# A change to a kernel

A Trainium2 kernel in Tile. Each change is traced through the code before it is run; then its result is given, and at the end why.

## The inputs

From the reference program:

~~~python
D_MODEL = 1024
BATCH = 1
SEQ = 2048
DEPTH = 1
HEAD_DIM = 64
CONV_WIDTH = D_MODEL // 2
CONV_GROUPS = CONV_WIDTH // HEAD_DIM
CONV_K = 3
LRU_WIDTH = D_MODEL
LRU_HEADS = LRU_WIDTH // HEAD_DIM
LRU_CONV_K = 4
LRU_C = 8.0
MIX_WIDTH = CONV_WIDTH + LRU_WIDTH
IN_COLS = 3 * CONV_WIDTH + 2 * LRU_WIDTH
D_FF = 4 * D_MODEL
EPS = 1e-6
kernel_name = "hymba_style_shortconv_rglru_block"
_drawn_inputs = setup_inputs
def setup_inputs(seed: int = 0) -> dict:
    key = jax.random.key(seed)
    ks = jax.random.split(key, 20)
    L = DEPTH
    nrm = jax.random.normal
    x = nrm(ks[0], (BATCH, SEQ, D_MODEL), jnp.float32)
    norm_mix_g = 1.0 + 0.02 * nrm(ks[1], (L, D_MODEL), jnp.float32)
    w_in = nrm(ks[2], (L, D_MODEL, IN_COLS), jnp.float32) * D_MODEL ** -0.5
    conv_w = nrm(ks[3], (L, CONV_K, CONV_WIDTH), jnp.float32) * CONV_K ** -0.5
    rnn_conv_w = nrm(ks[4], (L, LRU_CONV_K, LRU_WIDTH), jnp.float32) * LRU_CONV_K ** -0.5
    rnn_conv_b = 0.01 * nrm(ks[5], (L, LRU_WIDTH), jnp.float32)
    w_a = nrm(ks[6], (L, LRU_HEADS, HEAD_DIM, HEAD_DIM), jnp.float32) * HEAD_DIM ** -0.5
    b_a = 0.01 * nrm(ks[7], (L, LRU_WIDTH), jnp.float32)
    w_x = nrm(ks[8], (L, LRU_HEADS, HEAD_DIM, HEAD_DIM), jnp.float32) * HEAD_DIM ** -0.5
    b_x = 0.01 * nrm(ks[9], (L, LRU_WIDTH), jnp.float32)
    a_c = jax.random.uniform(ks[10], (L, LRU_WIDTH), jnp.float32, 0.9, 0.999)
    s = a_c ** (1.0 / LRU_C)
    lru_lambda = jnp.log(s) - jnp.log1p(-s)
    g_norm_conv = 1.0 + 0.02 * nrm(ks[11], (L, CONV_WIDTH), jnp.float32)
    g_norm_rnn = 1.0 + 0.02 * nrm(ks[12], (L, LRU_WIDTH), jnp.float32)
    w_out = nrm(ks[13], (L, MIX_WIDTH, D_MODEL), jnp.float32) * MIX_WIDTH ** -0.5
    norm_mlp_g = 1.0 + 0.02 * nrm(ks[14], (L, D_MODEL), jnp.float32)
    w_mlp_in = nrm(ks[15], (L, D_MODEL, D_FF), jnp.float32) * D_MODEL ** -0.5
    w_mlp_out = nrm(ks[16], (L, D_FF, D_MODEL), jnp.float32) * D_FF ** -0.5
    final_norm_g = 1.0 + 0.02 * nrm(ks[17], (D_MODEL,), jnp.float32)
    return {"x": x, "norm_mix_g": norm_mix_g, "w_in": w_in, "conv_w": conv_w,
            "rnn_conv_w": rnn_conv_w, "rnn_conv_b": rnn_conv_b,
            "w_a": w_a, "b_a": b_a, "w_x": w_x, "b_x": b_x,
            "lru_lambda": lru_lambda, "g_norm_conv": g_norm_conv,
            "g_norm_rnn": g_norm_rnn, "w_out": w_out, "norm_mlp_g": norm_mlp_g,
            "w_mlp_in": w_mlp_in, "w_mlp_out": w_mlp_out,
            "final_norm_g": final_norm_g}
def setup_inputs(seed=0):
    import zlib
    import numpy as np
    out = dict(_drawn_inputs(seed))
    spreads = {}
    factors = {'b_a': 28.086,
     'b_x': 21.869,
     'g_norm_conv': 82.129,
     'g_norm_rnn': 62.939,
     'norm_mlp_g': 13.776,
     'final_norm_g': 23.358}
    for name, (base, spread) in spreads.items():
        noise = np.random.default_rng([zlib.crc32(name.encode()), seed]).standard_normal(out[name].shape)
        drawn = base * np.exp(spread * noise) if base else spread * noise
        out[name] = __import__('jax').numpy.asarray(drawn.astype(out[name].dtype))
    for name, factor in factors.items():
        out[name] = (out[name] * factor).astype(out[name].dtype)
    return out
~~~

## The kernel

This version passes the check below.

~~~python
from contextlib import ExitStack
import concourse.bass as bass
import concourse.tile as tile
from concourse import mybir
from concourse._compat import with_exitstack
from concourse.masks import make_identity
F32 = mybir.dt.float32
F32R = mybir.dt.float32r
AF = mybir.ActivationFunctionType
ALU = mybir.AluOpType
MUL, ADD, SUB, MAX = ALU.mult, ALU.add, ALU.subtract, ALU.max
P = 128
SEQ = 2048
D = 1024
KD = D // P
TB = 512
NB = SEQ // TB
NT = TB // P
NLRU = 8
NCONV = 4
COL_B, COL_C, COL_V, COL_X, COL_G = 0, 512, 1024, 1536, 2560
DFF = 4096
NS = DFF // 512
EPS = 1e-6
SLOTS = 42
WSLOTS = 14
AHEAD = 2
OUT_AHEAD = 2
LEAD = 6
XLOAD = 13
XNORM = 14
ZPOOL = True
ROWS = [
    ("conv_w", 12),
    ("rnn_conv_w", 32),
    ("rnn_conv_b", 8),
    ("b_a", 8),
    ("b_x", 8),
    ("lru_lambda", 8),
    ("g_norm_conv", 4),
    ("g_norm_rnn", 8),
]
@with_exitstack
def block_kernel(
    ctx: ExitStack,
    tc: tile.TileContext,
    x,
    norm_mix_g,
    w_in,
    conv_w,
    rnn_conv_w,
    rnn_conv_b,
    w_a,
    b_a,
    w_x,
    b_x,
    lru_lambda,
    g_norm_conv,
    g_norm_rnn,
    w_out,
    norm_mlp_g,
    w_mlp_in,
    w_mlp_out,
    final_norm_g,
    out,
):
    nc = tc.nc
    V = nc.vector
    x = x[0]
    w_in = w_in[0]
    w_out = w_out[0]
    w1 = w_mlp_in[0]
    w2 = w_mlp_out[0]
    outf = out[0]
    cp = ctx.enter_context(tc.tile_pool(name="cp", bufs=1))
    hp = ctx.enter_context(tc.tile_pool(name="hp", bufs=2))
    tp = ctx.enter_context(tc.tile_pool(name="tp", bufs=SLOTS - WSLOTS))
    wp = ctx.enter_context(tc.tile_pool(name="wp", bufs=WSLOTS))
    sp = ctx.enter_context(tc.tile_pool(name="sp", bufs=4))
    psp = ctx.enter_context(
        tc.tile_pool(name="psp", bufs=4, space=bass.MemoryType.PSUM)
    )
    def temp(name, shape=(P, 2, TB), dt=F32):
        return tp.tile(list(shape), dt, tag="t", name=name)
    def wtile(name, shape, dt=F32):
        return wp.tile(list(shape), dt, tag="w", name=name)
    def psum(name, shape=(P, 2, TB)):
        return psp.tile(list(shape), F32, tag="ps", name=name)
    def small(name):
        return sp.tile([P, NT], F32, tag=name, name=name)
    def src_col(w, col):
        v = w[:, col : col + 256].rearrange("(k p) c -> p k c", p=P)
        return [v[:, 0:4, :], v[:, 4:8, :]], (P, 4, 256)
    def src_row(w, row):
        v = w[row : row + 256, :].rearrange("(j p) n -> p j n", p=P)
        return [v[:, 0:1, :], v[:, 1:2, :]], (P, 1, D)
    def src_quad(w, row):
        v = w[row : row + 512, :].rearrange("(h j p) n -> p h j n", p=P, j=2)
        return [
            v[:, i, :, 512 * c : 512 * c + 512] for i in range(2) for c in range(2)
        ], (P, 2, 512)
    units = []
    for b in range(NB):
        for pr in range(4):
            units.append(("x%d" % pr, src_col(w_in, COL_X + 256 * pr)))
            units.append(("g%d" % pr, src_col(w_in, COL_G + 256 * pr)))
        for pr in range(2):
            for nm, col in (("c", COL_C), ("v", COL_V), ("b", COL_B)):
                units.append((nm + str(pr), src_col(w_in, col + 256 * pr)))
        for pr in range(4):
            units.append(("oB%d" % pr, src_row(w_out, 512 + 256 * pr)))
        for pr in range(2):
            units.append(("oA%d" % pr, src_row(w_out, 256 * pr)))
        for g in range(2 * NS):
            units.append(("m%d" % g, src_col(w1, 256 * g)))
        for j in range(2):
            units.append(("r%d" % j, src_row(w2, DFF - 512 + 256 * j)))
    raws = {}
    splits = {}
    cursor = [0]
    def load_tiles(srcs, shape, name, new):
        tiles = []
        for s in srcs:
            r = new(name, shape)
            nc.sync.dma_start(r, s)
            tiles.append(r)
        return tiles
    def split_into(hi, lo, src, lo_engine=None):
        nc.scalar.copy(hi, src)
        (lo_engine or V).tensor_tensor(lo, src, hi.bitcast(F32), SUB)
    def load_unit(u):
        if u < len(units) and u not in raws and u not in splits:
            raws[u] = load_tiles(*units[u][1], "raw", wtile)
    def split_unit(u, lo_engine=None):
        if u >= len(units) or u in splits:
            return
        load_unit(u)
        shape = units[u][1][1]
        his, los = [], []
        for r in raws.pop(u):
            hi = wtile("w_hi", shape, F32R)
            lo = wtile("w_lo", shape, F32R)
            split_into(hi, lo, r, lo_engine)
            his.append(hi)
            los.append(lo)
        splits[u] = (his, los)
    def take(nm, ahead=AHEAD, lo_engine=None):
        u = cursor[0]
        assert units[u][0] == nm, (units[u][0], nm)
        cursor[0] += 1
        for v in range(u + 1, u + ahead + 1):
            load_unit(v)
        if ahead:
            load_unit(u + ahead + 1)
        for v in range(u + 1, u + ahead + 1):
            split_unit(v, lo_engine)
        return splits.pop(u)
    def passes(s, m):
        return [(s[0], m[0]), (s[0], m[1]), (s[1], m[0])]
    def mm_cols(ps, w, h, j, lo=0, hi=TB, ks=range(KD)):
        for k in ks:
            pl = passes(w, h)
            for i, (ws, hs) in enumerate(pl):
                nc.tensor.matmul(
                    ps[:, j, lo:hi],
                    ws[k // 4][:, k % 4, j * P : (j + 1) * P],
                    hs[:, k, lo:hi],
                    start=k == 0 and i == 0,
                    stop=k == KD - 1 and i == len(pl) - 1,
                )
    def col_unit(nm, h, ahead=AHEAD):
        w = take(nm, ahead)
        ps = psum("ps_" + nm[0])
        for ks in (range(4), range(4, KD)):
            for j in range(2):
                mm_cols(ps, w, h, j, ks=ks)
        return ps
    def mm_rows(ps, y, w, j, t, first, final):
        pl = passes(y, w)
        for i, (ys, ws) in enumerate(pl):
            for half in range(2):
                nc.tensor.matmul(
                    ps[:, half, :],
                    ys[:, j, t * P : (t + 1) * P],
                    ws[j][:, 0, half * 512 : (half + 1) * 512],
                    start=first and i == 0,
                    stop=final and i == len(pl) - 1,
                )
    ident = cp.tile([P, P], F32, name="ident")
    make_identity(nc, ident)
    ones = cp.tile([P, 1], F32, name="ones")
    nc.gpsimd.memset(ones, 1.0)
    xt = {}
    def load_x(b, ths=(0, 1)):
        for th in ths:
            for dh in range(2):
                r = temp("x")
                r0 = b * TB + th * 256
                nc.sync.dma_start(
                    r,
                    x[r0 : r0 + 256, dh * 512 : dh * 512 + 512].rearrange(
                        "(t p) d -> p t d", p=P
                    ),
                )
                xt[b, th, dh] = r
    def x_half(b, t, dh):
        return xt[b, t // 2, dh][:, t % 2, :]
    def gain(src):
        g = temp("gain", (P, D))
        nc.sync.dma_start(g, src[None, :].broadcast_to([P, D]))
        return g
    def load_gates():
        res = []
        for src in (w_a, w_x):
            r = temp("gate_raw", (P, NLRU, P))
            nc.gpsimd.memset(r, 0.0)
            sv = src[0].rearrange("(c e) i j -> e i c j", e=2)
            for e in range(2):
                nc.sync.dma_start(
                    r[64 * e : 64 * e + 64, :, 64 * e : 64 * e + 64], sv[e]
                )
            hi = temp("gate_hi", (P, NLRU, P), F32R)
            lo = temp("gate_lo", (P, NLRU, P), F32R)
            split_into(hi, lo, r, nc.gpsimd)
            res.append((hi, lo))
        return res
    load_x(0, (0,))
    gmix = gain(norm_mix_g[0])
    load_unit(0)
    load_x(0, (1,))
    load_unit(1)
    warm = cp.tile([P, 1], F32, name="warm")
    nc.scalar.activation(warm, ones, AF.Sqrt)
    nrows = sum(n for _, n in ROWS)
    prow = temp("prow", (P, P))
    srcs = dict(
        conv_w=conv_w[0].rearrange("k (c q) -> (k c) q", q=P),
        rnn_conv_w=rnn_conv_w[0].rearrange("k (c q) -> (k c) q", q=P),
        rnn_conv_b=rnn_conv_b.rearrange("o (c q) -> (o c) q", q=P),
        b_a=b_a.rearrange("o (c q) -> (o c) q", q=P),
        b_x=b_x.rearrange("o (c q) -> (o c) q", q=P),
        lru_lambda=lru_lambda.rearrange("o (c q) -> (o c) q", q=P),
        g_norm_conv=g_norm_conv.rearrange("o (c q) -> (o c) q", q=P),
        g_norm_rnn=g_norm_rnn.rearrange("o (c q) -> (o c) q", q=P),
    )
    off = {}
    o = 0
    for nm, n in ROWS:
        nc.sync.dma_start(prow[o : o + n, :], srcs[nm])
        off[nm] = o
        o += n
    def rstd_of(dst, v, n):
        a = small("rs_a")[:, :n]
        s = small("rs_s")[:, :n]
        q = small("rs_q")[:, :n]
        V.tensor_scalar(a, v, 1.0 / D, EPS, MUL, ADD)
        root = nc.scalar.activation(s, a, AF.Sqrt)
        V.reciprocal(s, s)
        if n == 1:
            V.scalar_tensor_tensor(q, s, a, s, MUL, MUL)
        else:
            V.tensor_mul(q, s, s)
            V.tensor_mul(q, q, a)
        V.tensor_scalar(q, q, -0.5, 1.5, MUL, ADD)
        V.tensor_mul(dst, s, q)
        return root.ins
    junk = [cp.tile([P, TB], F32, name="junk")] * 2
    HALF = [slice(0, 512), slice(512, D)]
    def norm_tile(b, t, g, spread=False):
        ss = small("ss")
        rs = small("rs")[:, 0:1]
        if spread:
            sq = junk
            xs = [x_half(b, t, i) for i in range(2)]
        else:
            xs = temp("xs")
            xs = [xs[:, i, :] for i in range(2)]
            sq = xs
        for i in range(2):
            nc.scalar.activation(
                sq[i], x_half(b, t, i), AF.Square, accum_out=ss[:, i : i + 1]
            )
        V.tensor_add(ss[:, 0:1], ss[:, 0:1], ss[:, 1:2])
        root = rstd_of(rs, ss[:, 0:1], 1)
        if spread:
            for i, sl in enumerate(HALF):
                nc.scalar.activation(xs[i], xs[i], AF.Copy, scale=rs)
                nc.gpsimd.tensor_tensor(xs[i], xs[i], g[:, sl], MUL)
            return xs, root
        for i, sl in enumerate(HALF):
            V.scalar_tensor_tensor(xs[i], x_half(b, t, i), rs, g[:, sl], MUL, MUL)
        return xs, root
    def new_h():
        return (
            hp.tile([P, KD, TB], F32R, tag="h", name="h_hi"),
            hp.tile([P, KD, TB], F32R, tag="h", name="h_lo"),
        )
    def to_h(xs, h, t, parts=1):
        ps = psum("tps", (P, KD, P))
        for k in range(KD):
            nc.tensor.transpose(ps[:, k, :], xs[k // 4][:, k % 4 * P : (k % 4 + 1) * P], ident)
        sl = slice(t * P, (t + 1) * P)
        w = KD // parts
        for i in range(parts):
            ks = slice(i * w, (i + 1) * w)
            hi = nc.scalar.copy(h[0][:, ks, sl], ps[:, ks, :])
            lo = V.tensor_sub(h[1][:, ks, sl], ps[:, ks, :], h[0][:, ks, sl].bitcast(F32))
        return hi.ins, lo.ins
    start_x = psum("start_x")
    with tc.manual_schedule(
        engines={nc.scalar.engine, nc.vector.engine, nc.tensor.engine}
    ):
        h = new_h()
        x01 = [norm_tile(0, t, gmix)[0] for t in range(2)]
        for t in range(2):
            to_h(x01[t], h, t)
        split_unit(0)
        w = take("x0", ahead=0)
        for j in range(2):
            mm_cols(start_x, w, h, j, 0, 256)
        x23 = [norm_tile(0, t, gmix)[0] for t in range(2, NT)]
        for t in range(2, NT):
            to_h(x23[t - 2], h, t)
        for j in range(2):
            mm_cols(start_x, w, h, j, 256, TB)
        split_unit(1)
    gates = load_gates()
    split_unit(2, nc.gpsimd)
    prm = cp.tile([P, nrows], F32, name="prm")
    pps = psum("pps", (P, P))
    nc.tensor.transpose(pps[:, :nrows], prow[:nrows, :], ident[:nrows, :nrows])
    V.tensor_copy(prm, pps[:, :nrows])
    def par(nm, i):
        return prm[:, off[nm] + i : off[nm] + i + 1]
    lam = prm[:, off["lru_lambda"] : off["lru_lambda"] + 8]
    L8 = [P, NLRU]
    l_neg = cp.tile(L8, F32, name="l_neg")
    l_abs = cp.tile(L8, F32, name="l_abs")
    l_u = cp.tile(L8, F32, name="l_u")
    l_d = cp.tile(L8, F32, name="l_d")
    l_w = cp.tile(L8, F32, name="l_w")
    l_w2 = cp.tile(L8, F32, name="l_w2")
    l_s = cp.tile(L8, F32, name="l_s")
    sp4 = cp.tile(L8, F32, name="sp4")
    sp8 = cp.tile(L8, F32, name="sp8")
    V.tensor_scalar(l_neg, lam, -1.0, 0.0, MUL, MAX)
    V.scalar_tensor_tensor(l_abs, l_neg, 2.0, lam, MUL, ADD)
    nc.scalar.activation(l_u, l_abs, AF.Exp, scale=-1.0)
    V.tensor_scalar(l_d, l_u, 2.0, None, ADD)
    V.reciprocal(l_d, l_d)
    V.tensor_mul(l_w, l_u, l_d)
    V.tensor_mul(l_w2, l_w, l_w)
    V.tensor_scalar(l_s, l_w2, 2.0 / 15, 2.0 / 13, MUL, ADD)
    for n in (11, 9, 7, 5, 3, 1):
        V.tensor_mul(l_s, l_s, l_w2)
        V.tensor_scalar(l_s, l_s, 2.0 / n, None, ADD)
    V.tensor_mul(l_s, l_s, l_w)
    V.tensor_add(l_s, l_s, l_neg)
    V.tensor_scalar(sp4, l_s, -4.0, None, MUL)
    V.tensor_scalar(sp8, l_s, -8.0, None, MUL)
    halo = cp.tile([P, NLRU, 3], F32, name="halo")
    haloc = cp.tile([P, NCONV, 2], F32, name="haloc")
    state = cp.tile([P, NLRU, 1], F32, name="state")
    nc.gpsimd.memset(halo, 0.0)
    nc.gpsimd.memset(haloc, 0.0)
    nc.gpsimd.memset(state, 0.0)
    def split_y(y, nm, c0):
        hi = temp("y_hi", dt=F32R)
        lo = temp("y_lo", dt=F32R)
        for j in range(2):
            g = par(nm, c0 + j)
            nc.scalar.activation(hi[:, j, :], y[:, j, :], AF.Copy, scale=g)
            V.scalar_tensor_tensor(
                lo[:, j, :], y[:, j, :], g, hi[:, j, :].bitcast(F32), MUL, SUB
            )
        return (hi, lo)
    def add_sq(acc, y, q):
        nc.gpsimd.tensor_tensor(q, y, y, MUL)
        if acc is None:
            return q
        nc.gpsimd.tensor_tensor(acc, acc, q, ADD)
        return acc
    def stats(acc, n, nm):
        nc.gpsimd.tensor_tensor(acc[:, 0, :], acc[:, 0, :], acc[:, 1, :], ADD)
        ps = psum("sps", (P, NT))
        for t in range(NT):
            nc.tensor.matmul(
                ps[:, t : t + 1],
                acc[:, 0, t * P : (t + 1) * P],
                ones,
                start=True,
                stop=True,
            )
        ss = small("ys_" + nm)
        V.tensor_scalar(ss, ps, float(D) / n, None, MUL)
        r = small("yr_" + nm)
        rstd_of(r, ss, NT)
        return r
    def lru_conv(pr, h, first=False):
        c0 = 2 * pr
        psx = start_x if first else col_unit("x%d" % pr, h)
        xr_in = temp("xr_in", (P, 2, TB + 3))
        nc.scalar.copy(xr_in[:, :, 0:3], halo[:, c0 : c0 + 2, :])
        nc.scalar.copy(xr_in[:, :, 3:], psx)
        nc.gpsimd.tensor_copy(halo[:, c0 : c0 + 2, :], xr_in[:, :, TB : TB + 3])
        xr = temp("xr")
        for j in range(2):
            c = c0 + j
            V.tensor_scalar(
                xr[:, j, :],
                xr_in[:, j, 0:TB],
                par("rnn_conv_w", c),
                par("rnn_conv_b", c),
                MUL,
                ADD,
            )
            for k in range(1, 4):
                V.scalar_tensor_tensor(
                    xr[:, j, :],
                    xr_in[:, j, k : k + TB],
                    par("rnn_conv_w", 8 * k + c),
                    xr[:, j, :],
                    MUL,
                    ADD,
                )
        xr_hl = (temp("xr_hi", dt=F32R), temp("xr_lo", dt=F32R))
        split_into(*xr_hl, xr)
        return xr, xr_hl
    def lru_gelu(pr, h):
        psg = col_unit("g%d" % pr, h)
        g = temp("g")
        s = temp("s")
        nc.scalar.copy(g, psg)
        nc.scalar.activation(s, psg, AF.Square)
        V.tensor_scalar(s, s, 0.044715, 1.0, MUL, ADD)
        V.tensor_mul(s, s, g)
        return g, s
    def lru_scan(pr, xrs, gs, acc):
        c0 = 2 * pr
        xr, xr_hl = xrs
        g, s = gs
        r = temp("r")
        gi = temp("gi")
        for j in range(2):
            c = c0 + j
            pr_ = psum("psri")
            for half, wg in enumerate(gates):
                pl = passes(wg, xr_hl)
                for i, (ws, xsrc) in enumerate(pl):
                    nc.tensor.matmul(
                        pr_[:, half, :],
                        ws[:, c, :],
                        xsrc[:, j, :],
                        start=i == 0,
                        stop=i == len(pl) - 1,
                    )
            nc.scalar.activation(r[:, j, :], pr_[:, 0, :], AF.Sigmoid, bias=par("b_a", c))
            nc.scalar.activation(gi[:, j, :], pr_[:, 1, :], AF.Sigmoid, bias=par("b_x", c))
        nc.gpsimd.tensor_tensor(gi, gi, xr, MUL)
        v = temp("v")
        for j in range(2):
            c = c0 + j
            nc.scalar.activation(v[:, j, :], r[:, j, :], AF.Tanh, scale=sp4[:, c : c + 1])
        nc.scalar.activation(s, s, AF.Tanh, scale=0.7978845608028654)
        for j in range(2):
            c = c0 + j
            nc.scalar.activation(r[:, j, :], r[:, j, :], AF.Exp, scale=sp8[:, c : c + 1])
        V.scalar_tensor_tensor(v, r, 1.0, v, ADD, MUL)
        V.tensor_scalar(r, v, 1.0, None, ADD)
        V.scalar_tensor_tensor(v, v, 2.0, v, ADD, MUL)
        nc.scalar.activation(v, v, AF.Sqrt, scale=-1.0)
        V.tensor_mul(gi, gi, v)
        for j in range(2):
            c = c0 + j
            V.tensor_tensor_scan(
                v[:, j, :], r[:, j, :], gi[:, j, :], state[:, c, :], MUL, ADD
            )
        nc.gpsimd.tensor_copy(state[:, c0 : c0 + 2, :], v[:, :, TB - 1 : TB])
        V.scalar_tensor_tensor(s, s, 1.0, g, ADD, MUL)
        V.scalar_tensor_tensor(s, v, 0.5, s, MUL, MUL)
        return s, add_sq(acc, s, v)
    def conv_c(pr, h):
        psc = col_unit("c%d" % pr, h)
        gc = temp("gc")
        nc.scalar.copy(gc, psc)
        return gc
    def conv_v(pr, h, gc):
        c0 = 2 * pr
        psv = col_unit("v%d" % pr, h)
        cv = temp("cv", (P, 2, TB + 2))
        nc.scalar.copy(cv[:, :, 0:2], haloc[:, c0 : c0 + 2, :])
        V.tensor_mul(cv[:, :, 2:], psv, gc)
        nc.gpsimd.tensor_copy(haloc[:, c0 : c0 + 2, :], cv[:, :, TB : TB + 2])
        u = temp("u")
        for j in range(2):
            c = c0 + j
            V.tensor_scalar(u[:, j, :], cv[:, j, 0:TB], par("conv_w", c), None, MUL)
            for k in range(1, 3):
                V.scalar_tensor_tensor(
                    u[:, j, :],
                    cv[:, j, k : k + TB],
                    par("conv_w", 4 * k + c),
                    u[:, j, :],
                    MUL,
                    ADD,
                )
        return u, cv[:, :, 0:TB]
    def conv_b(pr, h, acc, uq):
        u, q = uq
        psb = col_unit("b%d" % pr, h)
        V.tensor_mul(u, psb, u)
        return u, add_sq(acc, u, q)
    class Quad:
        ORDER = (1, 7, 2, 5, 6, 3, 4)
        def __init__(self, sg):
            self.sg = sg
            self.zz = [None, None]
            self.ready = {}
        def load(self):
            raw = load_tiles(*src_quad(w2, 512 * self.sg), "w2", temp)
            self.b11, self.b12, self.b21, self.b22 = raw
        def lhs(self, i):
            za, zb = self.zz
            a11, a21 = za[:, :, 0:256], za[:, :, 256:512]
            if zb is not None:
                a12, a22 = zb[:, :, 0:256], zb[:, :, 256:512]
            tt = nc.gpsimd.tensor_tensor
            if i == 1:
                return a11
            if i == 2:
                return a12
            if i == 4:
                return a22
            if i == 7:
                self.s = temp("s23", (P, 2, 2, 256))
                tt(self.s[:, 0], a11, a21, SUB)
                return self.s[:, 0]
            if i == 5:
                tt(a21, a21, a22, ADD)
                return a21
            if i == 6:
                tt(self.s[:, 1], a21, a11, SUB)
                return self.s[:, 1]
            if i == 3:
                tt(a12, a12, self.s[:, 1], SUB)
                return a12
        def rhs(self, i):
            tt = nc.gpsimd.tensor_tensor
            if i == 1:
                return self.b11
            if i == 2:
                return self.b21
            if i == 3:
                return self.b22
            if i == 7:
                t3 = temp("t3")
                tt(t3, self.b22, self.b12, SUB)
                return t3
            if i == 5:
                tt(self.b12, self.b12, self.b11, SUB)
                return self.b12
            if i == 6:
                self.t2 = temp("t2")
                tt(self.t2, self.b22, self.b12, SUB)
                return self.t2
            if i == 4:
                tt(self.b21, self.b21, self.t2, SUB)
                return self.b21
        def prepare(self, i):
            z = temp("z_hl", (P, 2, 2, 256), F32R)
            split_into(z[:, 0], z[:, 1], self.lhs(i), nc.gpsimd if ZPOOL else V)
            hi = temp("w_hi", dt=F32R)
            lo = temp("w_lo", dt=F32R)
            split_into(hi, lo, self.rhs(i))
            self.ready[i] = ((z[:, 0], z[:, 1]), (hi, lo))
        def multiply(self, i, acc):
            z, w = self.ready.pop(i)
            ps = psum("pso")
            pl = passes(z, w)
            for t in range(2):
                for p in range(2):
                    for n, (zs, ws) in enumerate(pl):
                        nc.tensor.matmul(
                            ps[:, t, :],
                            zs[:, p, t * P : (t + 1) * P],
                            ws[:, p, :],
                            start=p == 0 and n == 0,
                            stop=p == 1 and n == len(pl) - 1,
                        )
            if i in (1, 5, 6, 7) and self.sg == 0:
                nc.scalar.copy(acc[i], ps)
            else:
                V.tensor_add(acc[i], ps, acc[i])
    def split_plain(zz):
        hi = temp("z_hi", dt=F32R)
        lo = temp("z_lo", dt=F32R)
        split_into(hi, lo, zz)
        return hi, lo
    def multiply_plain(zs, ws, b, t):
        ps = psum("pso")
        for f in range(2):
            for j in range(2):
                mm_rows(ps, zs[f], ws[f], j, t, f == 0 and j == 0, f == 1 and j == 1)
        for dh in range(2):
            xv = x_half(b, t, dh)
            V.tensor_add(xv, ps[:, dh], xv)
    def finish(b):
        gfin = gain(final_norm_g)
        q = nc.gpsimd if b + 1 < NB else nc.sync
        for t in range(NT):
            ss = small("ss")
            rs = small("rs")[:, 0:1]
            for i in range(2):
                nc.scalar.activation(
                    junk[i], x_half(b, t, i), AF.Square, accum_out=ss[:, i : i + 1]
                )
            V.tensor_add(ss[:, 0:1], ss[:, 0:1], ss[:, 1:2])
            rstd_of(rs, ss[:, 0:1], 1)
            r0 = b * TB + t * P
            for i, sl in enumerate(HALF):
                xv = x_half(b, t, i)
                V.scalar_tensor_tensor(xv, xv, rs, gfin[:, sl], MUL, MUL)
                q.dma_start(outf[r0 : r0 + P, sl], xv)
    for b in range(NB):
        accA = accB = None
        ysB, ysA = [None] * 4, [None] * 2
        xr = lru_conv(0, h, b == 0)
        for pr in range(4):
            gs = lru_gelu(pr, h)
            nxt = lru_conv(pr + 1, h) if pr < 3 else conv_c(0, h)
            ysB[pr], accB = lru_scan(pr, xr, gs, accB)
            xr = nxt
        load_x(b)
        u = conv_v(0, h, xr)
        ysA[0], accA = conv_b(0, h, accA, u)
        gc = conv_c(1, h)
        u = conv_v(1, h, gc)
        rB = stats(accB, D, "B")
        ysA[1], accA = conv_b(1, h, accA, u)
        po = [psum("po") for _ in range(NT)]
        for pr in range(4):
            w = take("oB%d" % pr, ahead=OUT_AHEAD)
            y = split_y(ysB[pr], "g_norm_rnn", 2 * pr)
            for t in range(NT):
                for j in range(2):
                    mm_rows(po[t], y, w, j, t, pr == 0 and j == 0, pr == 3 and j == 1)
        for t in range(NT):
            for dh in range(2):
                xv = x_half(b, t, dh)
                V.scalar_tensor_tensor(xv, po[t][:, dh], rB[:, t : t + 1], xv, MUL, ADD)
        rA = stats(accA, 512, "A")
        gmlp = gain(norm_mlp_g[0])
        po = [psum("po") for _ in range(NT)]
        ws = [take("oA0", ahead=2, lo_engine=nc.gpsimd), take("oA1", ahead=0)]
        ys = [split_y(ysA[pr], "g_norm_conv", 2 * pr) for pr in range(2)]
        h2 = new_h()
        xs = None
        for t in range(NT):
            for pr in range(2):
                for j in range(2):
                    mm_rows(po[t], ys[pr], ws[pr], j, t, pr == 0 and j == 0, pr == 1 and j == 1)
            for dh in range(2):
                xv = x_half(b, t, dh)
                V.scalar_tensor_tensor(xv, po[t][:, dh], rA[:, t : t + 1], xv, MUL, ADD)
            prev = xs
            xs, root = norm_tile(b, t, gmlp)
            if t:
                with tc.issue_after(root):
                    to_h(prev, h2, t - 1)
        quads = [Quad(sg) for sg in range(NS)]
        def square(g, ps):
            zz = temp("zz")
            nc.scalar.activation(zz, ps, AF.Relu)
            nc.scalar.activation(zz, zz, AF.Square)
            quads[g // 2].zz[g % 2] = zz
        quads[0].load()
        w = take("m0", ahead=0)
        ps = psum("psz")
        mm_cols(ps, w, h2, 0, 0, 256)
        mm_cols(ps, w, h2, 1, 0, 256, range(4))
        last_act, last_dve = to_h(xs, h2, NT - 1, 2)
        mm_cols(ps, w, h2, 1, 0, 256, range(4, KD))
        for j in range(2):
            mm_cols(ps, w, h2, j, 256, TB)
        c = cursor[0]
        with tc.issue_after(last_act), tc.issue_after(last_dve):
            split_unit(c)
            load_unit(c + 1)
        square(0, ps)
        acc = {1: temp("acc1"), 5: temp("acc5"), 6: temp("acc6"), 7: temp("acc7")}
        acc[2] = xt[b, 0, 0]
        acc[3] = xt[b, 0, 1]
        acc[4] = xt[b, 1, 0]
        seq = [("m", 1)]
        for sg in range(NS - 1):
            seq += [("m", 2 * sg + 2)] + [("p", sg, i) for i in Quad.ORDER[:4]]
            seq += [("m", 2 * sg + 3)] + [("p", sg, i) for i in Quad.ORDER[4:]]
        seq += [("t", t) for t in range(NT)]
        prods = [n for n, it in enumerate(seq) if it[0] == "p"]
        more = b + 1 < NB
        done = 0
        for n, it in enumerate(seq):
            while done < len(prods) and prods[done] <= n + LEAD:
                _, sg, i = seq[prods[done]]
                za, zb = quads[sg].zz
                if za is None or (zb is None and i not in (1, 7)):
                    break
                quads[sg].prepare(i)
                done += 1
                if i == 6 and sg + 2 < NS:
                    quads[sg + 1].load()
            if it[0] == "m":
                g = it[1]
                ps = col_unit("m%d" % g, h2, ahead=0)
                square(g, ps)
                c = cursor[0]
                split_unit(c)
                load_unit(c + 1)
                if more and g == XLOAD:
                    gmix = gain(norm_mix_g[0])
                    load_x(b + 1)
                if more and g == XNORM:
                    xsn = [norm_tile(b + 1, t, gmix, spread=True)[0] for t in range(NT)]
            elif it[0] == "p":
                _, sg, i = it
                quads[sg].multiply(i, acc)
                if sg == NS - 2:
                    if i == 6:
                        split_unit(cursor[0] + 1)
                        load_unit(cursor[0] + 2)
                        zl = [split_plain(zz) for zz in quads[NS - 1].zz]
                        if more:
                            h = new_h()
                            to_h(xsn[0], h, 0)
                    if i == 3 and more:
                        to_h(xsn[1], h, 1)
                    if i == 4:
                        if more:
                            to_h(xsn[2], h, 2)
                        x11, x12 = xt[b, 0, 0], xt[b, 0, 1]
                        x21, x22 = xt[b, 1, 0], xt[b, 1, 1]
                        for dst, src in (
                            (x11, acc[1]),
                            (acc[6], acc[1]),
                            (acc[5], acc[6]),
                            (x12, acc[5]),
                            (x22, acc[5]),
                            (x22, acc[7]),
                            (acc[7], acc[6]),
                            (x21, acc[7]),
                        ):
                            nc.gpsimd.tensor_tensor(dst, dst, src, ADD)
            else:
                t = it[1]
                if t == 0:
                    wl = [take("r%d" % j, ahead=0) for j in range(2)]
                multiply_plain(zl, wl, b, t)
                if more and t == 0:
                    to_h(xsn[3], h, 3)
                    split_unit(cursor[0])
                    load_unit(cursor[0] + 1)
                if more and t == 2:
                    split_unit(cursor[0] + 1)
                    gates = load_gates()
        if more:
            finish(b)
    finish(NB - 1)
_INS = ["x", "norm_mix_g", "w_in", "conv_w", "rnn_conv_w", "rnn_conv_b", "w_a", "b_a",
        "w_x", "b_x", "lru_lambda", "g_norm_conv", "g_norm_rnn", "w_out", "norm_mlp_g",
        "w_mlp_in", "w_mlp_out", "final_norm_g"]
_OUTS = [((1, 2048, 1024), "float32")]
def kernel(**inputs):
    import numpy as _np
    import concourse.bacc as _bacc
    import concourse.tile as _tile
    from concourse import mybir as _mybir
    from concourse.bass_utils import run_bass_kernel_spmd as _run
    nc = _bacc.Bacc("TRN2", target_bir_lowering=False, num_devices=1)
    arrays, args = {}, []
    for name in _INS:
        a = _np.ascontiguousarray(inputs[name])
        arrays[f"in_{name}_dram"] = a
        args.append(nc.dram_tensor(f"in_{name}_dram", a.shape, _mybir.dt.from_np(a.dtype), kind="ExternalInput").ap())
    for i, (shape, dtype) in enumerate(_OUTS):
        dt = _mybir.dt.from_np(_np.dtype(dtype))
        args.append(nc.dram_tensor(f"out_{i}_dram", shape, dt, kind="ExternalOutput").ap())
    with _tile.TileContext(nc) as tc:
        block_kernel(tc, *args)
    r = _run(nc, [arrays], core_ids=[0])
    return r.results[0]["out_0_dram"]
~~~

## The check

Each version is built for the chip and then run in the instruction-level simulator with its race detector on. The run must end, and the outputs must be finite and agree with the reference within bounds. A version can fail by a data race, a semaphore race, a deadlock, NaN or inf, wrong values, a read of memory that it has not written, or a refusal by the build. The simulator fills memory that was never written with NaN and refuses most reads of bytes that still belong to an earlier tile. Tile gives a tile its slot at its first write; tiles of one tag take their slots in the order in which the code first writes them, while other ready work may be reordered; a deadlock over slots is found when the kernel is built.

## Change 1, to the kernel above

~~~diff
--- before.py
+++ after.py
@@ -28,6 +28,8 @@
 OUT_AHEAD = 2
 LEAD = 6
 XLOAD = 13
+XSQ = 13
+XTLOAD = 13
 XNORM = 14
 ZPOOL = True
 ROWS = [
@@ -62,6 +64,7 @@
     w_mlp_in,
     w_mlp_out,
     final_norm_g,
+    x_t,
     out,
 ):
     nc = tc.nc
@@ -188,9 +191,10 @@
                 )
     ident = cp.tile([P, P], F32, name="ident")
     make_identity(nc, ident)
-    ones = cp.tile([P, 1], F32, name="ones")
+    ones = cp.tile([P, P], F32, name="ones")
     nc.gpsimd.memset(ones, 1.0)
     xt = {}
+    xtt = {}
     def load_x(b, ths=(0, 1)):
         for th in ths:
             for dh in range(2):
@@ -203,6 +207,18 @@
                     ),
                 )
                 xt[b, th, dh] = r
+    def load_xt(b, ths=None):
+        for q in range(2 if ths else 4):
+            r = temp("xT", (P, 4, 256) if ths else (P, 2, TB))
+            if ths:
+                th = ths[0]
+                c0 = b * TB + th * 256
+                src = x_t[q * 512 : q * 512 + 512, c0 : c0 + 256]
+                xtt[b, q, th] = r
+            else:
+                src = x_t[q * 256 : q * 256 + 256, b * TB : b * TB + TB]
+                xtt[b, q] = r
+            nc.sync.dma_start(r, src.rearrange("(k p) s -> p k s", p=P))
     def x_half(b, t, dh):
         return xt[b, t // 2, dh][:, t % 2, :]
     def gain(src):
@@ -224,13 +240,16 @@
             split_into(hi, lo, r, nc.gpsimd)
             res.append((hi, lo))
         return res
+    g_row = temp("g_row", (KD, P))
     load_x(0, (0,))
-    gmix = gain(norm_mix_g[0])
+    nc.sync.dma_start(g_row, norm_mix_g[0].rearrange("(k p) -> k p", p=P))
+    load_xt(0, (0,))
     load_unit(0)
     load_x(0, (1,))
+    load_xt(0, (1,))
     load_unit(1)
     warm = cp.tile([P, 1], F32, name="warm")
-    nc.scalar.activation(warm, ones, AF.Sqrt)
+    nc.scalar.activation(warm, ones[:, 0:1], AF.Sqrt)
     nrows = sum(n for _, n in ROWS)
     prow = temp("prow", (P, P))
     srcs = dict(
@@ -264,32 +283,43 @@
         V.tensor_scalar(q, q, -0.5, 1.5, MUL, ADD)
         V.tensor_mul(dst, s, q)
         return root.ins
-    junk = [cp.tile([P, TB], F32, name="junk")] * 2
+    junk = cp.tile([P, TB], F32, name="junk")
     HALF = [slice(0, 512), slice(512, D)]
-    def norm_tile(b, t, g, spread=False):
+    def norm_tile(b, t, g):
         ss = small("ss")
         rs = small("rs")[:, 0:1]
-        if spread:
-            sq = junk
-            xs = [x_half(b, t, i) for i in range(2)]
-        else:
-            xs = temp("xs")
-            xs = [xs[:, i, :] for i in range(2)]
-            sq = xs
+        xs = temp("xs")
         for i in range(2):
             nc.scalar.activation(
-                sq[i], x_half(b, t, i), AF.Square, accum_out=ss[:, i : i + 1]
+                xs[:, i, :], x_half(b, t, i), AF.Square, accum_out=ss[:, i : i + 1]
             )
         V.tensor_add(ss[:, 0:1], ss[:, 0:1], ss[:, 1:2])
         root = rstd_of(rs, ss[:, 0:1], 1)
-        if spread:
-            for i, sl in enumerate(HALF):
-                nc.scalar.activation(xs[i], xs[i], AF.Copy, scale=rs)
-                nc.gpsimd.tensor_tensor(xs[i], xs[i], g[:, sl], MUL)
-            return xs, root
         for i, sl in enumerate(HALF):
-            V.scalar_tensor_tensor(xs[i], x_half(b, t, i), rs, g[:, sl], MUL, MUL)
+            V.scalar_tensor_tensor(xs[:, i, :], x_half(b, t, i), rs, g[:, sl], MUL, MUL)
         return xs, root
+    def norm_rows(b, ts):
+        n = len(ts)
+        s2 = [small("s2_%d" % i)[:, :n] for i in range(2)]
+        rs = small("rs_x")[:, :n]
+        for i in range(2):
+            for k, t in enumerate(ts):
+                nc.scalar.activation(
+                    junk, x_half(b, t, i), AF.Square, accum_out=s2[i][:, k : k + 1]
+                )
+        V.tensor_add(s2[0], s2[0], s2[1])
+        rstd_of(rs, s2[0], n)
+        return rs
+    def spread_rows(rs, n):
+        diag = temp("diag", (P, n, P))
+        for k in range(n):
+            V.tensor_scalar(diag[:, k, :], ident, rs[:, k : k + 1], None, MUL)
+        ps = psum("bc", (P, n * P))
+        nc.tensor.matmul(ps, ones, diag.rearrange("p n q -> p (n q)"), start=True, stop=True)
+        return ps
+    def scale_rows(r, k0, ps, n):
+        for k in range(n):
+            V.scalar_tensor_tensor(r[:, k, :], r[:, k, :], gmix[:, k0 + k : k0 + k + 1], ps, MUL, MUL)
     def new_h():
         return (
             hp.tile([P, KD, TB], F32R, tag="h", name="h_hi"),
@@ -298,7 +328,7 @@
     def to_h(xs, h, t, parts=1):
         ps = psum("tps", (P, KD, P))
         for k in range(KD):
-            nc.tensor.transpose(ps[:, k, :], xs[k // 4][:, k % 4 * P : (k % 4 + 1) * P], ident)
+            nc.tensor.transpose(ps[:, k, :], xs[:, k // 4, k % 4 * P : (k % 4 + 1) * P], ident)
         sl = slice(t * P, (t + 1) * P)
         w = KD // parts
         for i in range(parts):
@@ -306,23 +336,28 @@
             hi = nc.scalar.copy(h[0][:, ks, sl], ps[:, ks, :])
             lo = V.tensor_sub(h[1][:, ks, sl], ps[:, ks, :], h[0][:, ks, sl].bitcast(F32))
         return hi.ins, lo.ins
+    gmix = cp.tile([P, KD], F32, name="gmix")
     start_x = psum("start_x")
     with tc.manual_schedule(
         engines={nc.scalar.engine, nc.vector.engine, nc.tensor.engine}
     ):
         h = new_h()
-        x01 = [norm_tile(0, t, gmix)[0] for t in range(2)]
-        for t in range(2):
-            to_h(x01[t], h, t)
-        split_unit(0)
-        w = take("x0", ahead=0)
-        for j in range(2):
-            mm_cols(start_x, w, h, j, 0, 256)
-        x23 = [norm_tile(0, t, gmix)[0] for t in range(2, NT)]
-        for t in range(2, NT):
-            to_h(x23[t - 2], h, t)
-        for j in range(2):
-            mm_cols(start_x, w, h, j, 256, TB)
+        gps = psum("gps", (P, KD))
+        nc.tensor.transpose(gps, g_row, ident[:KD, :KD])
+        V.tensor_copy(gmix, gps)
+        for th in range(2):
+            sl = slice(256 * th, 256 * th + 256)
+            bc = spread_rows(norm_rows(0, (2 * th, 2 * th + 1)), 2)
+            for q in range(2):
+                r = xtt[0, q, th]
+                ks = slice(4 * q, 4 * q + 4)
+                scale_rows(r, 4 * q, bc, 4)
+                split_into(h[0][:, ks, sl], h[1][:, ks, sl], r)
+            if th == 0:
+                split_unit(0)
+                w = take("x0", ahead=0)
+            for j in range(2):
+                mm_cols(start_x, w, h, j, 256 * th, 256 * th + 256)
         split_unit(1)
     gates = load_gates()
     split_unit(2, nc.gpsimd)
@@ -387,7 +422,7 @@
             nc.tensor.matmul(
                 ps[:, t : t + 1],
                 acc[:, 0, t * P : (t + 1) * P],
-                ones,
+                ones[:, 0:1],
                 start=True,
                 stop=True,
             )
@@ -612,7 +647,7 @@
             rs = small("rs")[:, 0:1]
             for i in range(2):
                 nc.scalar.activation(
-                    junk[i], x_half(b, t, i), AF.Square, accum_out=ss[:, i : i + 1]
+                    junk, x_half(b, t, i), AF.Square, accum_out=ss[:, i : i + 1]
                 )
             V.tensor_add(ss[:, 0:1], ss[:, 0:1], ss[:, 1:2])
             rstd_of(rs, ss[:, 0:1], 1)
@@ -698,6 +733,9 @@
         seq += [("t", t) for t in range(NT)]
         prods = [n for n, it in enumerate(seq) if it[0] == "p"]
         more = b + 1 < NB
+        def x_to_h(q):
+            ks = slice(2 * q, 2 * q + 2)
+            split_into(h[0][:, ks], h[1][:, ks], xtt[b + 1, q])
         done = 0
         for n, it in enumerate(seq):
             while done < len(prods) and prods[done] <= n + LEAD:
@@ -717,10 +755,15 @@
                 split_unit(c)
                 load_unit(c + 1)
                 if more and g == XLOAD:
-                    gmix = gain(norm_mix_g[0])
                     load_x(b + 1)
+                if more and g == XSQ:
+                    rs = norm_rows(b + 1, range(NT))
+                if more and g == XTLOAD:
+                    load_xt(b + 1)
                 if more and g == XNORM:
-                    xsn = [norm_tile(b + 1, t, gmix, spread=True)[0] for t in range(NT)]
+                    bc = spread_rows(rs, NT)
+                    for q in range(4):
+                        scale_rows(xtt[b + 1, q], 2 * q, bc, 2)
             elif it[0] == "p":
                 _, sg, i = it
                 quads[sg].multiply(i, acc)
@@ -731,12 +774,12 @@
                         zl = [split_plain(zz) for zz in quads[NS - 1].zz]
                         if more:
                             h = new_h()
-                            to_h(xsn[0], h, 0)
+                            x_to_h(0)
                     if i == 3 and more:
-                        to_h(xsn[1], h, 1)
+                        x_to_h(1)
                     if i == 4:
                         if more:
-                            to_h(xsn[2], h, 2)
+                            x_to_h(2)
                         x11, x12 = xt[b, 0, 0], xt[b, 0, 1]
                         x21, x22 = xt[b, 1, 0], xt[b, 1, 1]
                         for dst, src in (
@@ -756,7 +799,7 @@
                     wl = [take("r%d" % j, ahead=0) for j in range(2)]
                 multiply_plain(zl, wl, b, t)
                 if more and t == 0:
-                    to_h(xsn[3], h, 3)
+                    x_to_h(3)
                     split_unit(cursor[0])
                     load_unit(cursor[0] + 1)
                 if more and t == 2:
@@ -777,8 +820,9 @@
     from concourse.bass_utils import run_bass_kernel_spmd as _run
     nc = _bacc.Bacc("TRN2", target_bir_lowering=False, num_devices=1)
     arrays, args = {}, []
-    for name in _INS:
-        a = _np.ascontiguousarray(inputs[name])
+    for name in _INS + ["x_t"]:
+        a = inputs["x"][0].T if name == "x_t" else inputs[name]
+        a = _np.ascontiguousarray(a)
         arrays[f"in_{name}_dram"] = a
         args.append(nc.dram_tensor(f"in_{name}_dram", a.shape, _mybir.dt.from_np(a.dtype), kind="ExternalInput").ap())
     for i, (shape, dtype) in enumerate(_OUTS):
~~~

### Trace

1. Hunks in order.
 - Constants: `XSQ = 13` and `XTLOAD = 13` are added.
 - Signature: `x_t` comes after `final_norm_g`.
 - `ones` grows to `[P, P]`, and `xtt` is new.
 - `load_xt`: tag "t" tiles, `(P,4,256)` or `(P,2,TB)`.
 - Prologue loads: `g_row` `(KD,P)`; the gain broadcast is dropped.
 - `warm` and `stats` use `ones[:, 0:1]`.
 - `junk` becomes one tile, `norm_tile` loses `spread`, and `to_h` indexes a 3-D `xs`.
 - `norm_rows`, `spread_rows` and `scale_rows`: tags `s2_0`, `s2_1`, `rs_x`; tag "t" tile `diag`; tag "ps" tile `bc`.
 - First block: `gmix` `[P,8]` in `cp`, `gps` in "ps".
 - Main loop: `x_to_h`, `norm_rows` and `load_xt` at g=13, `spread_rows` and `scale_rows` at g=14.
 - Host: `x[0].T` is passed as `x_t`.

2. Host and signature. Arguments are `_INS`, then `x_t`, then the output, which matches `final_norm_g, x_t, out`. The array is [1024, 2048]. In `load_xt(0, (0,))`, q=1 takes rows 512..1023 and columns 0..255, giving `(P,4,256)`. In the steady form, q=3 takes rows 768..1023, giving `(P,2,512)`. All are in bounds.

3. `g_row` and `gmix`. The DMA fills 8 partitions before `nc.tensor.transpose(gps, g_row, ident[:KD, :KD])`. The output is [128, 8], so `gmix[p,k]` holds gain k·128+p. It is written under that name before `scale_rows` reads it, and no later line rebinds it.

4. Does the broadcast compute the right factor? `diag[p,k,q] = ident[p,q]*rs[p,k]`, and the matmul with all-ones weights yields rs[q,k] in column k·128+q on every partition. That column is token k·128+q, the order of `x_t`. The width is at most 512 fp32, one PSUM bank as the Trainium skill's PSUM page limits a matmul. `scale_rows` has a single PSUM tensor input on VectorE, which that page allows. Legal and correct.

5. Layout of `h`. In the first block, q=1 covers `ks` 4..7, features 512 and up, and `xtt[0,1,th]` holds those rows. In the steady form, q=3 covers `ks` 6..7, rows 768 and up. `x_to_h` reads `h` late, after `h = new_h()`. The first x values are read by `norm_rows` only, and `load_x(b)` reloads x for the residual. Values close.

6. Space, in bytes per partition with 32-byte padding. `tp`: 28 × 4128 = 115584. `wp`: 14 × 4096 = 57344. `hp`: 32768. `cp`: 512 + 512 + 32 + 2048 + 352 + 288 + 96 + 32 + 32 + 32 = 3936. `sp`: 12 tags × 4 × 32 = 1536. The total is 211168, against about 212,800 (about 208 KiB). It fits, with about 1,600 left.

7. Prologue slots. Tag "t" takes x, `g_row`, xT, `prow`, two `diag` and the gate tiles, fewer than 28 live. Tag "ps" takes `gps`, `bc`, `start_x`, `bc`, `pps`; each `bc` is released by its `scale_rows`. No tile there waits on a later one.

8. Steady state: can the new PSUM tile `bc` be written when its turn comes? Items around it for sg=5 and 6: `m13`, p(5,6), p(5,3), p(5,4), `m14`, p(6,1), p(6,7), p(6,2), p(6,5), `m15`, p(6,6). The loop prepares products with index at most n+6.
 - At or before `m13`: (6,1) and (6,7), since `zz[0]` of quad 6 came from `m12`.
 - Body of `m13`: `zz` of 13, then `load_x`, `norm_rows`, `load_xt`.
 - At item p(5,6): (6,2). At p(5,3): (6,5). At `m14`, before its body: (6,6).
 - Body of `m14`: `col_unit`, `square`, then `spread_rows`, which writes `diag` and then `bc`.

9. Order of the tags. In "t", the tiles of (6,5) and (6,6) come before `diag`. In "ps", `bc` comes after psz of `m14` and before the `pso` of p(6,1). So p(6,1) cannot write its PSUM tile until `bc` has been written, and `bc` reads `diag`.

10. Count of "t" tiles that cannot be released before `bc`, when the tiles of (6,5) come up:
 - `xt[b]`, serving as `acc[2]`, `acc[3]`, `acc[4]` and x22: 4.
 - `acc` 1, 5, 6, 7: 4.
 - Quad 6 `b11`, `b12`, `b21`, `b22`: 4, loaded when (5,6) was prepared.
 - Quad 6 `zz`: 2; `s23`: 1.
 - Ready (6,1), (6,7), (6,2), each `z_hl`, `w_hi`, `w_lo`: 9.
 - `xT`: 4, needed by `scale_rows` and later `x_to_h`.
 The sum is 28, and `tp` has `SLOTS - WSLOTS` = 28 slots. The four x tiles of `load_x(b + 1)` are not counted, because the ScalarE squares free them without any later tile. Quad 5's tiles also drain, since p(5,6), p(5,3) and p(5,4) precede `bc` in "ps".

11. Can reordering release enough? (6,5) needs three slots. The in-place `tt(self.b12, self.b12, self.b11, SUB)` may run early and is the last reader of `b11`, so one slot comes free and `z_hl` can take it. Its `w_hi` then needs another. `b12` waits for the split into `w_hi` itself and for (6,6); `b21` and `b22` wait for (6,4) and (6,3); both `zz` wait for (6,6), (6,3) and (6,4); `s23` waits for (6,6) and (6,3). The ready triples wait for multiplies after `bc`, and `xT` waits for `bc`. Nothing is released.

12. The cycle: `w_hi` of (6,5) waits for a "t" slot. The next to be released are those of p(6,1). Its `pso` waits behind `bc` in "ps". `bc` waits for `diag`, and `diag` stands behind `w_hi` of (6,5) in "t". It closes in block 0 already, where `more` is true.

13. Does the version before the change have this cycle? It normalised x in place at `XNORM` with no PSUM tile and no "t" tile between `m14` and p(6,1). The psz of `m14` needs no "t" slot to be written, and three other PSUM slots serve p(6,1), which then frees its triple. The new `diag` and `bc` pair adds the missing link.

14. Remaining places. `x_to_h` writes `h` after `m15`, so both "h" slots can be released by `h2`. `ones[:, 0:1]` keeps `stats` a one-column matmul. `junk` is rewritten by ScalarE only and never read. `norm_tile` and `to_h` agree on the 3-D `xs`. No fault there.

15. Weighing. Arithmetic, layouts, operand rules and space close. The slot cycle of step 12 follows from the code order of both tags and a count that fills all 28 slots, independent of timing. It is met when the kernel is built, before any value is computed. The forecast is a deadlock over tile slots at the `spread_rows` call at g=14; the remaining doubt lies in the slot count.

Verdict before the run: it deadlocks (chance of passing: 10 in 100).

### Result

The version deadlocked.

~~~text
DeadlockException: Deadlock detected!
Tile w_lo_4020 (needed by I-4023, InstTensorTensor from kernel.py::133) is waiting for a slot of tag 't' of pool 'tp' (bufs=28); all of that tag's slots are held by acc1_2148, acc5_2149, acc6_2150, acc7_2151, s23_3882, w2_3732, w2_3734, w2_3736, w_hi_3863, w_hi_3886, w_hi_3997, w_hi_4019, w_lo_3864, w_lo_3887, w_lo_3998, xT_3986, xT_3988, xT_3990, xT_3992, x_1122, x_1124, x_1126, x_1128, z_hl_3860, z_hl_3881, z_hl_3994, z_hl_4015, zz_3941.
Tile w_hi_4384 (needed by I-4386, InstTensorCopy from kernel.py::132) is waiting for a slot of tag 'w' of pool 'wp' (bufs=14); all of that tag's slots are held by raw_4299, raw_4301, w_hi_4114, w_hi_4118, w_hi_4265, w_hi_4269, w_hi_4291, w_hi_4295, w_lo_4115, w_lo_4119, w_lo_4266, w_lo_4270, w_lo_4292, w_lo_4296.
If the tiles on a line above must be live at the same time, raise bufs= for their tag or give some of them another tag.
  line 831, in kernel: with _tile.TileContext(nc) as tc:
~~~

## Trying a fix

Step 12 found this cycle; only the stuck tile is one later: w_lo_4020 follows z_hl_4015 and w_hi_4019, since one zz, zz_3941, is held. The second line, w_hi_4384 in 'wp', is likely its consequence. `diag` needs storage outside tag 't'; `junk` has its exact size.

~~~diff
--- before.py
+++ after.py
@@ -312,9 +312,9 @@
         return rs
     def spread_rows(rs, n):
-        diag = temp("diag", (P, n, P))
+        diag = junk[:, : n * P]
         for k in range(n):
-            V.tensor_scalar(diag[:, k, :], ident, rs[:, k : k + 1], None, MUL)
+            V.tensor_scalar(diag[:, k * P : (k + 1) * P], ident, rs[:, k : k + 1], None, MUL)
         ps = psum("bc", (P, n * P))
-        nc.tensor.matmul(ps, ones, diag.rearrange("p n q -> p (n q)"), start=True, stop=True)
+        nc.tensor.matmul(ps, ones, diag, start=True, stop=True)
         return ps
     def scale_rows(r, k0, ps, n):
~~~

`bc` now needs no new 't' slot: `junk` is free after the squares of `norm_rows`, and `scale_rows` works in place. So p(6,1) and p(6,7) can follow and release six slots for the rest of (6,5), (6,6) and `zz`. No space is added. Later squares must wait for the broadcast matmul, which precedes them in code, also in the first block. Remaining risk is a later slot cycle or fault hidden by this one. Chance of passing: 86 in 100.

The patched version passed the check.

The pass confirms that `diag` in `junk` breaks the cycle, and the "w" wait went with it; the patched version was not run on a chip. The patch cures the fault and keeps the broadcast. "`junk` has its exact size" holds for four rows; the first block uses half. The code shows no other place to mend.

## Why change 1 failed

The deciding rule comes from the stated check: tiles of one tag are first written in code order. A slot that only a later product can free must therefore not be needed by the scratch tile on which that product's PSUM tile waits, or by a tile first written before that scratch tile in its tag.

Before the change nothing in "t" fed a PSUM tile placed between psz of `m14` and the `pso` of p(6,1). The tile `zz` of `m14` could wait in "t", because the other PSUM slots let the finished triples be used.

The patched version keeps `bc` at the same place in "ps", but its operand no longer stands in the "t" order.

On a chip. The build stops while the instructions are being ordered, so no program exists and nothing reaches a chip.

The trace in hindsight. Steps 9 to 12 decided it, with the right cycle. Step 11's "both `zz` wait for (6,6), (6,3) and (6,4)" is false: the last reader of quad 6's first `zz` is `tt(self.s[:, 1], a21, a11, SUB)`, which writes the already held `s23` and needs no new slot. Step 10's heading is false to the same extent: it counts `b11` and this first `zz` among the tiles that cannot be released before `bc`. So "Nothing is released" is false: that slot goes to `w_hi`, as `b11` went to `z_hl`. Step 12's "`w_hi` of (6,5)" should read `w_lo`. The total stays 28 − 2 + 2 = 28. The failing run settled the doubt over the slot count. The pass of the patched version bears out the values, layouts and space that the trace accepted, with `diag` moved into `junk`.

To carry over. When a change adds a PSUM tile and the scratch tile that it is computed from, list which tiles of both tags are first written before them and which only later products can free; count helper operations that write only tiles already held, and so need no new slot, as able to run early if nothing that they depend on waits for a slot.
